# A change to a kernel

A Trainium2 kernel in Tile. Each change is traced through the code before it is run; then its result is given, and at the end why.

## The inputs

From the reference program:

~~~python
D_MODEL = 1024
BATCH = 1
SEQ = 128
DEPTH = 4
DEC_BATCH = 1
DEC_SEQ = 512
PAST_LEN = 128
GRID_W = 64
N_MIXERS = 4
N_DA = (DEPTH + 3) // 4
N_NA = (DEPTH + 2) // 4
N_GQ = (DEPTH + 1) // 4
N_HY = DEPTH // 4
Q_BLOCK = 128
D_FF = 4 * D_MODEL
DA_DH = 64
DA_HEADS = D_MODEL // (2 * DA_DH)
NA_DH = 64
NA_HEADS = D_MODEL // NA_DH
NA_WIN_ROWS = 8
NA_WIN_COLS = 16
GQ_DH = 64
GQ_HEADS = D_MODEL // GQ_DH
GQ_KV_HEADS = 4
GQ_GROUP = GQ_HEADS // GQ_KV_HEADS
HY_ORDER = 2
HY_SHORT = 3
HY_BANDS = 16
HY_EMB = 1 + 2 * HY_BANDS
HY_FFN = 64
HY_DECAY_MIN = 3.07
HY_DECAY_MAX = 15.35
ROPE_BASE = 10000.0
LN_EPS = 1e-5
RMS_EPS = 1e-6
DN_ALPHA = (2 * DEPTH) ** 0.25
DN_BETA = (8 * DEPTH) ** -0.25
NEG_INF = -1e30
kernel_name = "hybrid_diffusion_trunk_step"
_first_inputs = setup_inputs
_narrow_inputs = setup_inputs
~~~

The reference program's inputs, by name, type and shape:

~~~text
x_prompt: float32 [1, 128, 1024]
x_sample: float32 [1, 512, 1024]
c: float32 [1, 1024]
cache_da_k: float32 [1, 1, 128, 8, 128]
cache_da_v: float32 [1, 1, 128, 8, 128]
cache_na_k: float32 [1, 1, 128, 16, 64]
cache_na_v: float32 [1, 1, 128, 16, 64]
cache_gq_k: float32 [1, 1, 128, 4, 64]
cache_gq_v: float32 [1, 1, 128, 4, 64]
c_ctx: float32 [1024]
ada_w: float32 [4, 1024, 6144]
ada_b: float32 [4, 6144]
ln_g: float32 [4, 2, 1024]
ln_b: float32 [4, 2, 1024]
mlp_w1: float32 [4, 1024, 4096]
mlp_w2: float32 [4, 4096, 1024]
da_w_qkv: float32 [1, 1024, 3072]
da_w_o: float32 [1, 1024, 1024]
da_lambda: float32 [1, 4, 64]
da_subln_g: float32 [1, 128]
na_w_qkv: float32 [1, 1024, 3072]
na_w_o: float32 [1, 1024, 1024]
na_rel_bias: float32 [1, 16, 15, 31]
gq_w_qkv: float32 [1, 1024, 1536]
gq_w_o: float32 [1, 1024, 1024]
gq_q_norm: float32 [1, 64]
gq_k_norm: float32 [1, 64]
hy_w_in: float32 [1, 1024, 3072]
hy_short_w: float32 [1, 3, 3072]
hy_short_b: float32 [1, 3072]
hy_ffn_w1: float32 [1, 33, 64]
hy_ffn_b1: float32 [1, 64]
hy_ffn_w2: float32 [1, 64, 64]
hy_ffn_b2: float32 [1, 64]
hy_ffn_freq: float32 [1, 64]
hy_ffn_w3: float32 [1, 64, 4096]
hy_log_decay: float32 [1, 4096]
hy_filter_bias: float32 [1, 2, 1024]
hy_w_o: float32 [1, 1024, 1024]
~~~

## The kernel

This version passes the check below. Parts that the changes do not touch are left out, as marked.

~~~python
import math
from contextlib import ExitStack
import numpy as np
import concourse.bass as bass
import concourse.tile as tile
from concourse import mybir
from concourse._compat import with_exitstack
F32 = mybir.dt.float32
F32R = mybir.dt.float32r
AF = mybir.ActivationFunctionType
ALU = mybir.AluOpType
AX = mybir.AxisListType
PSUM = bass.MemoryType.PSUM
P = 128
D = 1024
KD = D // P
CTX = 128
LAT = 512
TOK = CTX + LAT
NT = TOK // P
HALF = TOK // 2
DFF = 4096
GRID_W = 64
ROWS = LAT // GRID_W
# ... lines 25 to 31 left out
LSZ = KD * TOK
# ... lines 33 to 40 left out
def pair_dims():
    lo = np.concatenate([np.arange(0, 16), np.arange(32, 48)])
    return lo, lo + 16
def pair_cols(base_a, base_b):
    lo, hi = pair_dims()
# ... lines 46 to 55 left out
def rope_angles():
# ... lines 57 to 60 left out
    col = (t % GRID_W).astype(np.float32)[None, :] * inv[:, None]
    return np.concatenate([row, col], 0).astype(np.float32)
def shape_constants():
# ... lines 64 to 74 left out
    head = (np.arange(P) // 32) % 2
    c["hmask"] = np.stack([np.where(head == 0, 0.125, 0.0), np.where(head == 1, 0.125, 0.0)], 1).astype(np.float32)
    c["hones"] = (head[:, None] == head[None, :]).astype(np.float32)
    qc = np.arange(P) // ROWS
    masks = []
    for b, lo in ((0, 0), (1, -8), (3, -16)):
        kc = lo + np.arange(2 * P) // ROWS
# ... lines 82 to 93 left out
    pos = np.zeros((P, NT), np.float32)
# ... lines 95 to 109 left out
def hy_times():
    e, cp, r = np.meshgrid(np.arange(2), np.arange(GRID_W // 2), np.arange(ROWS), indexing="ij")
    return (r * GRID_W + 2 * cp + e).reshape(4, P)
def dft_tables(t):
# ... lines 114 to 116 left out
    fwd = np.stack([np.cos(arg), np.sin(arg)], 2)
# ... lines 118 to 126 left out
def prepare(inp):
# ... lines 128 to 141 left out
    for nm, wq, cf in (("da", g["da_w_qkv"][0], da_cols), ("na", g["na_w_qkv"][0], na_cols)):
# ... lines 143 to 148 left out
    for nm, wo in (("da", g["da_w_o"][0]), ("na", g["na_w_o"][0]), ("gq", g["gq_w_o"][0]), ("hy", g["hy_w_o"][0])):
# ... lines 150 to 156 left out
    for nm in ("da", "na", "gq"):
# ... lines 158 to 160 left out
    kc = np.arange(3 * P) // ROWS - 16
    rk = np.arange(3 * P) % ROWS
    qc, rq = np.arange(P) // ROWS, np.arange(P) % ROWS
# ... lines 164 to 166 left out
    both = pair_cols(0, 64) % 64
# ... lines 168 to 183 left out
def finish(r):
    y = r["y"]
    out = [y[:CTX][None], y[CTX:][lat_inverse()][None]]
    for nm, cf, n in (("da", da_cols, 8), ("na", na_cols, 8), ("gq", lambda i: pair_cols(128 * i, 128 * i + 64), 2)):
        k = np.empty((P, n * P), np.float32)
        for j in range(n):
            k[:, cf(j)] = r[nm + "_ks"][j].T
        shp = {"da": (1, 1, P, 8, 128), "na": (1, 1, P, 16, 64), "gq": (1, 1, P, 4, 64)}[nm]
        out.append(k.reshape(shp))
        out.append(r[nm + "_vs"].reshape(shp))
    return tuple(out)
class Trunk:
    HL = 5
    RAW = 3
    NS = 16
    def __init__(self, ctx, tc, a, outs, layers):
        self.ctx, self.tc, self.nc, self.a, self.o, self.layers = ctx, tc, tc.nc, a, outs, layers
        e = ctx.enter_context
        self.base = e(tc.tile_pool(name="base", bufs=1))
        self.psum = e(tc.tile_pool(name="psum", bufs=1, space=PSUM))
        self.dram = e(tc.tile_pool(name="dram", bufs=1, space=bass.MemoryType.DRAM))
# ... lines 205 to 209 left out
        self.pending = None
        self.tn = 0
    def L(self, dt, name):
        return self.base.tile([P, LSZ], dt, tag="L", bufs=5, name=name)
    def S(self, dt, name, n=640):
        self.tn += 1
        return self.base.tile([P, n], dt, tag="S", bufs=self.NS, name=f"{name}{self.tn}")
    def small(self, n, name):
        self.tn += 1
        return self.base.tile([P, n], F32, tag="small", bufs=12, name=f"{name}{self.tn}")
    def scratch(self, n, name, bufs=2):
        self.tn += 1
        return self.scr.tile([P, n], F32, tag=name, bufs=bufs, name=f"{name}{self.tn}")
    def b1(self, shape, name):
        self.tn += 1
        return self.psum.tile(shape, F32, tag="b1", bufs=4, name=f"{name}{self.tn}")
    def b2(self, shape, name):
        self.tn += 1
        return self.psum.tile(shape, F32, tag="b2", bufs=2, name=f"{name}{self.tn}")
    def weight_order(self):
        out = []
        for l in self.layers:
            if l in (0, 1):
                nm = "da" if l == 0 else "na"
# ... lines 234 to 237 left out
            elif l == 2:
                nm = "gq"
                out += [("gq_v", 0), ("gq_v", 1)] + [("gq_qk", i) for i in range(10)]
            else:
                nm = "hy"
# ... lines 243 to 276 left out
    def mm3(self, ps, w, x, start, stop):
        mm = self.nc.tensor.matmul
        mm(ps, w[0], x[0], start=start, stop=False)
        mm(ps, w[0], x[1], start=False, stop=False)
        mm(ps, w[1], x[0], start=False, stop=stop)
# ... lines 282 to 288 left out
    def setup(self):
# ... lines 290 to 307 left out
        self.gs = b.tile([P, KD, 2], F32, name="gs")
        self.bs = b.tile([P, KD, 2], F32, name="bs")
# ... lines 310 to 320 left out
    def ada_gen(self, l, ahead):
        nc = self.nc
        steps = 3 * (KD + 1)
        bufs = [self.ada_load(l, i) for i in range(ahead)]
        ps = None
        for step in range(steps):
# ... lines 327 to 338 left out
            if k == KD:
                row = self.S(F32, "adarow", 512)
                nc.scalar.copy(row, ps)
                pt = self.b1([P, 4, P], "adat")
# ... lines 343 to 355 left out
            yield
    def load_gates(self, l, which):
        self.gate = []
        for s in range(2):
            for h in range(2):
                t = self.S(F32, "gate", 512)
                self.nc.sync.dma_start(t, self.gate_d[l, which, s:s + 1, h * 512:(h + 1) * 512].to_broadcast([P, 512]))
                self.gate.append(t)
    def load_ln(self, l, j, last=False):
        self.lng, self.lnb = [], []
        for h in range(2):
            for nm, dst in (("ln_g", self.lng), ("ln_b", self.lnb)):
                t = self.S(F32, nm, 512)
                self.nc.sync.dma_start(t, self.a[nm][l, j:j + 1, h * 512:(h + 1) * 512].to_broadcast([P, 512]))
                if not last:
                    self.nc.gpsimd.tensor_scalar(out=t, in0=t, scalar1=ALPHA, scalar2=None, op0=ALU.mult)
                dst.append(t)
    def residual(self, ps, t, q):
# ... lines 374 to 383 stand in the diff
        sc, sh = self.modt[ln % 2][:, base + 1], self.modt[ln % 2][:, base]
        g = self.lnt[:, l, j, 0, :].unsqueeze(2).to_broadcast([P, KD, 2])
        b = self.lnt[:, l, j, 1, :].unsqueeze(2).to_broadcast([P, KD, 2])
        nc.vector.scalar_tensor_tensor(out=self.gs, in0=sc, scalar=1.0, in1=g, op0=ALU.add, op1=ALU.mult)
        nc.vector.scalar_tensor_tensor(out=self.bs, in0=sc, scalar=1.0, in1=b, op0=ALU.add, op1=ALU.mult)
        nc.vector.tensor_add(self.bs, self.bs, sh)
    def new_h(self):
        self.hh = self.L(F32R, f"hh{self.tn}").rearrange("p (k t) -> p k t", k=KD)
        self.hl = self.L(F32R, f"hl_{self.tn}").rearrange("p (k t) -> p k t", k=KD)
    def ln_norm(self, t):
        nc = self.nc
        r = self.r[:, t]
        st = self.small(12, "st").rearrange("p (a b) -> p a b", a=2)
        for h in range(2):
            nc.vector.bn_stats(st[:, h], r[:, h * 512:(h + 1) * 512])
        mv = self.small(2, "mv")
        nc.vector.bn_aggr(mv, st)
        rs = self.small(2, "rs")
        nc.scalar.activation(rs[:, 0:1], mv[:, 1:2], AF.Sqrt, bias=self.eps[:, 0:1], scale=1.0)
# ... lines 403 to 409 stand in the diff
        pss = [self.b1([P, 4, P], "lnt") for _ in range(2)]
# ... lines 411 to 427 stand in the diff
            r = self.r[:, t, h * 512:(h + 1) * 512]
            nc.vector.tensor_mul(r, r, self.lng[h])
            nc.vector.tensor_add(r, r, self.lnb[h])
        nc.sync.dma_start(self.o["y"][t * P:(t + 1) * P, :], self.r[:, t])
    def flush(self):
        p, self.pending = self.pending, None
        if p:
            p()
    def sublayer_end(self, l, j, group, last=False):
        if not last:
            self.modulation(l, j)
# ... lines 439 to 452 stand in the diff
            ps = self.b1([P, 256], "wo")
            c = slice(t * P, (t + 1) * P)
            for kh in range(2):
                u = units[q, kh]
                for kk in range(4):
                    k = 4 * kh + kk
                    f = slice(kk * 256, (kk + 1) * 256)
                    self.mm3(ps, (oth[:, k, c], otl[:, k, c]), (u[:, 0, f], u[:, 1, f]), k == 0, k == KD - 1)
            self.residual(ps, t, q)
        split(0)
        self.load_gates(l, 0)
        for q in range(2):
            for kh in range(2):
                units[q, kh] = self.wget((nm + "_o", 2 * q + kh))
            for t in range(NT):
                if q == 0 and t + 1 < NT:
                    split(t + 1)
                group(t, q)
        self.load_ln(l, 0)
        for q in (2, 3):
            for kh in range(2):
                units[q, kh] = self.wget((nm + "_o", 2 * q + kh), ahead=1)
        self.sublayer_end(l, 0, lambda t, i: group(t, 2 + i))
    def mlp(self, l, nxt, last):
        nc = self.nc
        ada = self.ada_gen(nxt, 1) if nxt is not None else iter(())
        ff = {}
        done = [0, 0]
        def ada_step():
            done[0] += 1
            while done[1] < 27 * done[0] / 58:
                done[1] += 1
                next(ada, None)
        def evac(u, half_ps, f):
# ... lines 487 to 489 left out
            hi, lo = ff[u // 4][:, 0, u % 4], ff[u // 4][:, 1, u % 4]
# ... lines 491 to 499 left out
        def w1_first(u0):
            ts = [self.wget(("w1", l, u0))]
            pss = [self.b2([P, 2, 512], "w1")]
# ... lines 503 to 515 left out
        def w2_group(u, ch, q, t):
            ps = self.b1([P, 256], "w2")
            c = slice(t * P, (t + 1) * P)
            for kk in range(4):
                f = slice(kk * 256, (kk + 1) * 256)
                self.mm3(ps, (ff[ch][:, 0, kk, c], ff[ch][:, 1, kk, c]), (u[:, 0, f], u[:, 1, f]), kk == 0, kk == 3)
            self.residual(ps, t, q)
        for ch in range(8):
            ff[ch] = self.L(F32R, f"ff{ch}").rearrange("p (a f t) -> p a f t", a=2, f=4)
            if ch == 0:
                w1_first(0)
                rest = (2, 3)
                self.load_gates(l, 1)
            else:
                rest = range(4)
            for f in rest:
                w1_unit(4 * ch + f)
                ada_step()
            if ch == 0:
                continue
            for q in range(4):
                u = self.wget(("w2", l, 4 * (ch - 1) + q))
                for t in range(NT):
                    w2_group(u, ch - 1, q, t)
                ada_step()
        for _ in ada:
            pass
        self.load_ln(l, 1, last)
        units = [self.wget(("w2", l, 28 + q), ahead=1) for q in range(4)]
        def close(t, i):
            for q in (2 * i, 2 * i + 1):
                w2_group(units[q], 7, q, t)
        self.sublayer_end(l, 1, close, last)
    def v_gen(self, nm, gr, vv, chunks, state):
# ... lines 550 to 556 stand in the diff
            for k in range(KD):
                u, kk = us[k // 4], k % 4
                f = slice(kk * 256, (kk + 1) * 256)
                self.mm3(ps, (self.hh[:, k, c], self.hl[:, k, c]), (u[:, 0, f], u[:, 1, f]), k == 0, k == KD - 1)
                if k == 3:
                    yield 1310
            nc.scalar.copy(vv[:, chunks[t], :], ps)
            yield 1310
        nc.sync.dma_start(self.o[nm + "_vs"][:, gr * 256:(gr + 1) * 256], vv[:, chunks[0], :])
    def project(self, nm, i, x):
        t = self.wget((nm + "_qk", i))
        for half in range(2):
            ps = self.b1([P, HALF], "qk")
            yield from self.half_a(ps, t, half)
            self.nc.scalar.copy(x[:, half * HALF:(half + 1) * HALF], ps)
    def rope(self, x, cs):
        nc = self.nc
        sw = self.S(F32, "sw")
        nc.scalar.copy(sw[0:64], x[64:128])
        nc.scalar.copy(sw[64:128], x[0:64])
# ... lines 577 to 590 stand in the diff
            pads.append((hi, lo))
        return pads, cp
    def split(self, hi, lo, x):
        self.nc.scalar.copy(hi, x)
        self.nc.vector.tensor_sub(lo, x, hi.bitcast(F32))
    def softmax_stats(self, ps, m):
        self.nc.vector.tensor_reduce(m, ps, axis=AX.XY, op=ALU.max, negate=True)
    def transposed(self, pr, n):
# ... lines 599 to 601 left out
        while done < n:
            c = min(3, n - done)
            ps = self.b1([P, 3 * P], "ptp")
# ... lines 605 to 607 left out
            if c == 3:
                nc.scalar.copy(dst, ps[:, :c * P])
# ... lines 610 to 613 left out
    def run_units(self, units):
        st = {}
        n = len(units)
        feed = lambda: None
        for s in range(n + 3):
            opening = None
            if s < n:
                unit, opening, feed = units[s]
                if opening:
# ... lines 623 to 632 left out
    def o_split(self, o, gain=None, norm=None):
# ... lines 634 to 636 left out
        def split(t):
            if norm is not None:
                ov = o[:, t].rearrange("p (h d) -> p h d", h=8)
                nc.gpsimd.tensor_mul(ov, ov, norm[:, t].unsqueeze(2).to_broadcast([P, 8, P]))
            c = slice(t * P, (t + 1) * P)
            ps = self.b2([P, KD, P], "ot")
            for k in range(KD):
                nc.tensor.transpose(ps[:, k], o[:, t, k * P:(k + 1) * P], self.ident)
            hi, lo = oth[:, :, c], otl[:, :, c]
            if gain is None:
                nc.scalar.copy(hi, ps)
                nc.vector.tensor_sub(lo, ps, hi.bitcast(F32))
            else:
                nc.scalar.activation(hi, ps, AF.Copy, scale=gain)
                nc.vector.scalar_tensor_tensor(out=lo, in0=ps, scalar=gain, in1=hi.bitcast(F32), op0=ALU.mult, op1=ALU.subtract)
        return oth, otl, split
    def mixer_attn(self, l):
        nc, tc, a = self.nc, self.tc, self.a
        da = l == 0
        nm = "da" if da else "na"
        with tc.tile_pool(name=f"at{l}", bufs=1) as scr:
            self.scr = scr
            o = self.L(F32, f"o{l}").rearrange("p (t f) -> p t f", t=NT)
            vv = self.L(F32, f"vv{l}").rearrange("p (a c f) -> p a c f", a=2, c=10)
            def v_of(j):
                return vv[:, (j // 2) % 2]
            if da:
                cs = scr.tile([P, 2, TOK], F32, name="rope")
                nc.sync.dma_start(cs, a["rope"])
                ss = scr.tile([P, NT, 8], F32, name="ss")
                neglam = self.lam(scr)
                sub = scr.tile([P, 1], F32, name="sub")
                nc.sync.dma_start(sub, a["da_sub"])
                nc.vector.tensor_scalar(out=sub, in0=sub, scalar1=1.0 - LAM_INIT, scalar2=None, op0=ALU.mult)
                chunks = (0, 1, 2, 3, 4)
                cch = 5
            else:
                msk = scr.tile([P, 3, 256], F32, name="msk")
# ... lines 675 to 680 stand in the diff
                if j % 2 == 0:
                    v = vv[:, gr % 2]
                    nc.sync.dma_start(v[:, cch, :], a[nm + "_cv"][:, gr * 256:(gr + 1) * 256])
                    yield from self.v_gen(nm, gr, v, chunks, nm + "_vs")
                    if not da:
                        nc.sync.dma_start(v[0:64, 6:10, :], v[64:128, 1:5, :])
                        nc.sync.dma_start(v[64:128, 6:10, :], v[0:64, 2:6, :])
                q = self.S(F32, "q32")
                yield from self.project(nm, 2 * j, q)
                if da:
                    self.rope(q, cs)
                k = self.S(F32, "k32")
                ck = self.scratch(P, "ck")
                nc.sync.dma_start(ck, a[nm + "_ck"][j])
                yield from self.project(nm, 2 * j + 1, k)
                nc.sync.dma_start(self.o[nm + "_ks"][j], k[:, 0:CTX])
                if da:
                    self.rope(k, cs)
                heads[j] = {"q": q, "k": k, "ck": ck}
            def opening(j):
                for _ in preps[j]:
                    pass
                h = heads[j]
                k = h["k"]
                h["pads"], h["cp"] = self.q_pads(h["q"])
                h["kc"] = self.scratch(P, "kc")
                nc.vector.tensor_copy(h["kc"], k[:, 0:CTX])
                h["kh"], h["kl"] = self.S(F32R, "kh"), self.S(F32R, "kl")
                if da:
                    parts = ((0, LAT, k[:, CTX:]), (LAT, TOK, h["ck"]))
                else:
                    parts = ((0, 256, k[:, CTX:CTX + 256]), (256, 384, h["ck"]), (384, 640, k[:, CTX + 256:]))
                for c0, c1, src in parts:
                    self.split(h["kh"][:, c0:c1], h["kl"][:, c0:c1], src)
# ... lines 715 to 724 stand in the diff
                            break
                        debt[0] -= c
                if da:
                    us = [DaUnit(self, heads, v_of(j), o, j, i, neglam, ss) for i in range(4)]
                else:
                    us = [NaUnit(self, heads, v_of(j), o, j, h, i, msk) for h in range(2) for i in range(4)]
                cu = CtxUnit(self, heads, v_of(j)[:, 0], o, j, neglam if da else None, ss if da else None)
                us = us[:1] + [cu] + us[1:]
                for n, u in enumerate(us):
                    stream.append((u, (lambda j=j: opening(j)) if n == 0 else None, feed))
            self.run_units(stream)
            if da:
                nc.scalar.activation(ss, ss, AF.Sqrt, bias=self.eps[:, 1:2], scale=1.0 / 128)
                nc.vector.reciprocal(ss, ss)
            self.out_proj(l, nm, *(self.o_split(o, sub, ss) if da else self.o_split(o)))
    def lam(self, scr):
        nc = self.nc
        t = self.S(F32, "lamp", 256).rearrange("p (a b) -> p a b", a=4)
        nc.sync.dma_start(t.rearrange("p a b -> p (a b)"), self.a["da_lam"].to_broadcast([P, 256]))
        pr = self.S(F32, "lampr", 128).rearrange("p (a b) -> p a b", a=2)
        for i in range(2):
            nc.vector.tensor_mul(pr[:, i], t[:, 2 * i], t[:, 2 * i + 1])
        s = scr.tile([P, 2], F32, name="lams")
        nc.vector.tensor_reduce(s, pr, axis=AX.X, op=ALU.add)
        nc.scalar.activation(s, s, AF.Exp)
        out = scr.tile([P, 1], F32, name="neglam")
# ... lines 751 to 756 stand in the diff
        add = eng.tensor_add
        if i == 0:
            add(bm[:, 0:256], st[:, 128:384], msk[:, 0])
            eng.memset(bm[:, 256:384], 0.0)
        elif i == 1:
            add(bm[:, 0:192], st[:, 64:256], msk[:, 1, 0:192])
            eng.memset(bm[:, 192:320], 0.0)
            add(bm[:, 320:384], st[:, 256:320], msk[:, 1, 192:256])
        elif i == 2:
            add(bm[:, 0:64], st[:, 64:128], msk[:, 1, 0:64])
            eng.memset(bm[:, 64:192], 0.0)
            add(bm[:, 192:384], st[:, 128:320], msk[:, 1, 64:256])
        else:
            eng.memset(bm[:, 0:128], 0.0)
            add(bm[:, 128:384], st[:, 0:256], msk[:, 2])
        return bm
    def mixer_gq(self, l):
        nc, tc, a = self.nc, self.tc, self.a
        with tc.tile_pool(name=f"at{l}", bufs=1) as scr:
            self.scr = scr
            o = self.L(F32, f"o{l}").rearrange("p (t f) -> p t f", t=NT)
            vx = scr.tile([P, 6, 256], F32, name="gqv")
            hon = scr.tile([P, P], F32, name="hones")
            nc.sync.dma_start(hon, a["hones"])
            gg = scr.tile([P, 4], F32, name="gqg")
            nc.sync.dma_start(gg, a["gq_g"])
            cs = [self.S(F32, "rope") for _ in range(2)]
# ... lines 784 to 786 left out
            for _ in self.v_gen("gq", 0, vx, (0, 1, 2, 3, 4), "gq_vs"):
                pass
            qa = self.L(F32, "qall").rearrange("p (k t) -> p k t", k=KD)
# ... lines 790 to 797 left out
            late = []
            def tail(i, x, sq):
# ... lines 800 to 803 left out
                nc.scalar.activation(rs.rearrange("p (a b) -> p a b", a=2), ps[:, :, :HALF], AF.Sqrt, bias=self.eps[:, 1:2], scale=1.0 / 64)
# ... lines 805 to 807 left out
                nc.scalar.copy(sw[0:64], x[64:128])
                nc.scalar.copy(sw[64:128], x[0:64])
# ... lines 810 to 812 left out
                if i >= 2:
                    nc.vector.tensor_mul(qa[:, i - 2], x, rs)
# ... lines 815 to 817 left out
                kcs[i] = scr.tile([P, P], F32, name=f"kc{i}")
                nc.vector.tensor_copy(kcs[i], x[:, 0:CTX])
                ck = self.scratch(P, "ck")
                nc.sync.dma_start(ck, a["gq_ck"][i])
                kh, kl = self.S(F32R, "kh"), self.S(F32R, "kl")
                self.split(kh[:, 0:LAT], kl[:, 0:LAT], x[:, CTX:])
                self.split(kh[:, LAT:], kl[:, LAT:], ck)
                kk[i] = (kh, kl)
            for i in range(10):
                x = self.S(F32, "x32")
                sq = self.S(F32, "sq")
                for _ in self.project("gq", i, x):
                    pass
                nc.scalar.activation(sq, x, AF.Square)
                late.append((i, x, sq))
                if len(late) > 1:
# ... lines 834 to 841 stand in the diff
                us = [GqUnit(self, heads, vx, o, j, h, i) for h in range(2) for i in range(4)]
# ... lines 843 to 854 stand in the diff
            n = int(np.prod(src.shape[1:]))
            flat = src.rearrange("p a b c -> p (a b c)") if len(src.shape) == 4 else (
                src.rearrange("p a b -> p (a b)") if len(src.shape) == 3 else src.rearrange("p a b c d -> p (a b c d)"))
            for c in range(0, n, 512):
                w = min(512, n - c)
                t = self.S(F32, "dftin", 512)
                nc.sync.dma_start(t[:, :w], flat[:, c:c + w])
                self.split(hi[:, at + c:at + c + w], lo[:, at + c:at + c + w], t[:, :w])
            out[nm] = (hi[:, at:at + n], lo[:, at:at + n])
            at += n
        return out
    def sine(self, x):
        nc = self.nc
        self.tn += 1
# ... lines 869 to 874 left out
        nc.vector.tensor_scalar(out=v, in0=x, scalar1=1.0 / TWO_PI, scalar2=None, op0=ALU.mult)
        nc.vector.tensor_scalar(out=v, in0=v, scalar1=magic, scalar2=None, op0=ALU.add)
        nc.vector.tensor_scalar(out=v, in0=v, scalar1=-magic, scalar2=None, op0=ALU.add)
        for c in (c1, c2, c3):
            nc.vector.scalar_tensor_tensor(out=x, in0=v, scalar=-c, in1=x, op0=ALU.mult, op1=ALU.add)
        nc.vector.tensor_scalar(out=x, in0=x, scalar1=3.1415925, scalar2=-3.1415925, op0=ALU.min, op1=ALU.max)
        nc.scalar.activation(x, x, AF.Sin)
    def hy_filters(self, feed):
        nc, a = self.nc, self.a
        self.h_d = self.dram.tile([2, 4, 2, P, 4, 256], F32, name="h_d")
        self.hc_d = self.dram.tile([2, 4, P, 2, 256], F32, name="hc_d")
        tabs = self.dft_load(("hyfwd", "hyfwdc"))
        fwd = [t.rearrange("p (a b c) -> p a b c", a=4, b=2) for t in tabs["hyfwd"]]
        fwc = [t.rearrange("p (a b) -> p a b", a=2) for t in tabs["hyfwdc"]]
        with self.tc.tile_pool(name="hyf", bufs=1) as scr:
            hid = scr.tile([P, TOK], F32, name="hid")
            nc.vector.memset(hid, 0.0)
            pos = scr.tile([P, NT], F32, name="hypos")
            nc.sync.dma_start(pos, a["hypos"])
            hb = scr.tile([64, 3], F32, name="hyb")
            nc.sync.dma_start(hb, a["hy_b"])
            w12 = scr.tile([P, 2, 64], F32, name="hyw12")
# ... lines 897 to 902 left out
            for i in range(2):
                ps = self.b2([P, 2, 512], "hid")
                for h in range(2):
                    nc.tensor.matmul(ps[0:64, h, :HALF], w12[:, i], x[:, h * HALF:(h + 1) * HALF], start=True, stop=True)
                nc.vector.tensor_scalar(out=hid[0:64].rearrange("p (a b) -> p a b", a=2), in0=ps[0:64, :, :HALF], scalar1=hb[:, i:i + 1], scalar2=hb[:, 2:3], op0=ALU.add, op1=ALU.mult)
                self.sine(hid[0:64])
                x = hid
                feed()
            ha, hb2 = self.S(F32R, "ha"), self.S(F32R, "hb")
# ... lines 912 to 982 stand in the diff
            for ct in range(2):
                t = self.wget(("hy_in", self.wi_hy), ahead=1)
                self.wi_hy += 1
                u = self.S(F32, "u")
                for half in range(2):
                    if half and self.pending:
                        self.flush()
                    ps = self.b1([P, HALF], "hyin")
                    yield from self.half_a(ps, t, half)
                    nc.scalar.copy(u[:, half * HALF:(half + 1) * HALF], ps)
# ... lines 993 to 995 left out
    def hy_conv(self, x, u, w):
        nc = self.nc
        w0, w1, w2, b = (w[:, i:i + 1] for i in range(4))
        def acc(dst, src, wt):
            nc.vector.scalar_tensor_tensor(out=dst, in0=src, scalar=wt, in1=dst, op0=ALU.mult, op1=ALU.add)
        ul = u[:, CTX:].rearrange("p (c e r) -> p e c r", e=2, r=ROWS)
        xl = x[:, CTX:].rearrange("p (e c r) -> p e c r", e=2, r=ROWS)
        for e in range(2):
            nc.scalar.activation(xl[:, e], ul[:, e], AF.Identity, bias=b, scale=w1)
        nc.scalar.activation(x[:, 0:CTX], u[:, 0:CTX], AF.Identity, bias=b, scale=w1)
# ... lines 1006 to 1014 left out
    def hy_order(self, gr, o, zin, gates, natural, tabs, work, feed):
        nc = self.nc
        fwd, inv, fwc, ivc = tabs
        hs = self.base.tile([P, 2, 1024], F32, tag="hl", bufs=self.HL, name=f"hs{self.tn}")
        nc.sync.dma_start(hs, self.h_d[o, gr].rearrange("k p j c -> p k (j c)"))
        hs = hs.rearrange("p k (q s c) -> p k q s c", q=2, s=2)
# ... lines 1021 to 1037 left out
        py = [self.b1([P, 2, 256], "py") for _ in range(2)]
# ... lines 1039 to 1044 left out
        for kt in range(2):
            kc = slice(kt * P, kt * P + P)
# ... lines 1047 to 1082 left out
        ps = self.b1([P, 2, 256], "zfc")
# ... lines 1084 to 1101 left out
    def mixer_hy(self, l):
        nc, a = self.nc, self.a
        with self.tc.tile_pool(name=f"hy{l}", bufs=1) as scr:
# ... lines 1105 to 1118 left out
            fwd = [t.rearrange("p (a b c) -> p a b c", a=4, b=2) for t in tb["hyfwd"]]
            inv = [t.rearrange("p (a b c d) -> p a b c d", a=2, b=2, c=2) for t in tb["hyinv"]]
            fwc = [t.rearrange("p (a b) -> p a b", a=2) for t in tb["hyfwdc"]]
# ... lines 1122 to 1126 left out
            debt = [0.0]
            for g in range(4):
                for o in range(2):
                    stop = (g, 2) if o == 0 else (g + 1, 0)
                    def feed(ns):
                        debt[0] += ns
                        while debt[0] > 0 and stop + (1,) not in xs:
                            c = next(gen, None)
                            if c is None:
                                break
                            debt[0] -= c
# ... lines 1138 to 1155 left out
    def start(self):
# ... lines 1157 to 1159 left out
        bufs = self.L(F32, "adaw0")
# ... lines 1161 to 1168 left out
        for _ in ada:
# ... lines 1170 to 1182 left out
    def run(self):
        tc = self.tc
        self.start()
        for n, l in enumerate(self.layers):
# ... lines 1187 to 1193 left out
            with tc.tile_pool(name=f"mlp{l}", bufs=1) as scr:
# ... lines 1195 to 1197 left out
class Unit:
    def score_mm(self, ps, q, kh, kl, cols):
        mm = self.k.nc.tensor.matmul
        qh, ql = q
# ... lines 1202 to 1204 left out
class GqUnit(Unit):
    def __init__(self, k, heads, v, o, j, h, i):
# ... lines 1207 to 1209 left out
        self.vcol = slice(kv * 64, kv * 64 + 64)
        self.head = gq_heads(j)[h]
    def scores(self):
        k, hd = self.k, self.heads[self.j]
        ps = k.b2([P, 2, 512], "s")
        self.score_mm(ps, hd["pads"][self.h], hd["kh"], hd["kl"], FULL)
        m = k.small(2, "m")
        k.softmax_stats(ps[:, :, :HALF], m[:, 0:1])
        e = k.S(F32, "e")
        k.nc.scalar.activation(e.rearrange("p (a b) -> p a b", a=2), ps[:, :, :HALF], AF.Exp, bias=m[:, 0:1], scale=1.0, accum_out=m[:, 1:2])
# ... lines 1220 to 1223 left out
    def values(self, st):
        pt, m = st
        k, nc = self.k, self.k.nc
        ps = k.b1([P, 64], "pv")
        for c in range(5):
            nc.tensor.matmul(ps, pt[:, c * P:(c + 1) * P], self.v[:, 1 + c, self.vcol], start=c == 0, stop=c == 4)
        r = k.small(2, "ri")
        nc.vector.reciprocal(r[:, 0:1], m[:, 1:2])
        nc.vector.tensor_scalar(out=self.o[:, 1 + self.i, self.head * 64:self.head * 64 + 64], in0=ps, scalar1=r[:, 0:1], scalar2=None, op0=ALU.mult)
FULL = [((slice(None), h, slice(0, HALF)), slice(h * HALF, (h + 1) * HALF)) for h in range(2)]
class NaUnit(Unit):
    START = (0, 64, 192, 256)
    CHUNK = (1, 6, 7, 3)
    def __init__(self, k, heads, v, o, j, h, i, msk):
        self.k, self.heads, self.v, self.o, self.j, self.h, self.i, self.msk = k, heads, v, o, j, h, i, msk
        self.qs = slice(i * P, (i + 1) * P)
        self.head = 2 * j + h
# ... lines 1241 to 1250 stand in the diff
        m = k.small(4, "m")
        e = k.S(F32, "e", 384)
        nc.vector.tensor_tensor_reduce(out=e, in0=ps[:, 0, 0:384], in1=bm, op0=ALU.add, op1=ALU.max, scale=1.0, scalar=-3.0e38, accum_out=m[:, 2:3])
        nc.vector.tensor_scalar(out=m[:, 0:1], in0=m[:, 2:3], scalar1=-1.0, scalar2=None, op0=ALU.mult)
        nc.scalar.activation(e, e, AF.Exp, bias=m[:, 0:1], scale=1.0, accum_out=m[:, 1:2])
        return e, m
# ... lines 1257 to 1259 left out
    def values(self, st):
        pt, m = st
        k, nc = self.k, self.k.nc
        ps = k.b1([P, 64], "pv")
        for c in range(3):
            nc.tensor.matmul(ps, pt[:, c * P:(c + 1) * P], self.v[:, self.CHUNK[self.i] + c, self.vcol], start=c == 0, stop=c == 2)
        r = k.small(2, "ri")
        nc.vector.reciprocal(r[:, 0:1], m[:, 1:2])
        nc.vector.tensor_scalar(out=self.o[:, 1 + self.i, self.head * 64:self.head * 64 + 64], in0=ps, scalar1=r[:, 0:1], scalar2=None, op0=ALU.mult)
def da_combine(nc, e0, e1, m, neglam):
    nc.vector.reciprocal(m[:, 4:6], m[:, 2:4])
    nc.vector.tensor_mul(m[:, 5:6], m[:, 5:6], neglam)
    nc.vector.tensor_scalar(out=e1, in0=e1, scalar1=m[:, 5:6], scalar2=None, op0=ALU.mult)
# ... lines 1273 to 1279 stand in the diff
        self.k, self.heads, self.v, self.o, self.j, self.i, self.neglam, self.ss = k, heads, v, o, j, i, neglam, ss
        self.qs = slice(i * P, (i + 1) * P)
        self.vcol = slice((j % 2) * P, (j % 2) * P + P)
    def scores(self):
        k, nc, hd = self.k, self.k.nc, self.heads[self.j]
        m = k.small(6, "m")
        es = []
        for h in range(2):
            ps = k.b2([P, 2, 512], "s")
            self.score_mm(ps, hd["pads"][h], hd["kh"], hd["kl"], FULL)
            k.softmax_stats(ps[:, :, :HALF], m[:, h:h + 1])
            e = k.S(F32, "e")
            nc.scalar.activation(e.rearrange("p (a b) -> p a b", a=2), ps[:, :, :HALF], AF.Exp, bias=m[:, h:h + 1], scale=1.0, accum_out=m[:, 2 + h:3 + h])
            es.append(e)
# ... lines 1294 to 1297 left out
    def values(self, pt):
        k, nc = self.k, self.k.nc
        ps = k.b1([P, P], "pv")
# ... lines 1301 to 1303 left out
class CtxUnit(Unit):
    def __init__(self, k, heads, v, o, j, neglam, ss, gq=False):
        self.k, self.heads, self.v, self.o, self.j, self.neglam, self.ss, self.gq = k, heads, v, o, j, neglam, ss, gq
    def scores(self):
        k, nc, hd = self.k, self.k.nc, self.heads[self.j]
        ps = k.b1([P, 2, P], "sc")
        for h in range(2):
            nc.tensor.matmul(ps[:, h], hd["cp"][:, h], hd["kc"], start=True, stop=True)
# ... lines 1312 to 1325 left out
    def values(self, st):
# ... lines 1327 to 1333 left out
        ps = k.b1([P, 2, 64], "pv")
        for h in range(2):
            if self.gq:
                head, vc = gq_heads(j)[h], (2 * (j // 4) + h) * 64
            else:
                head, vc = 2 * j + h, ((2 * j + h) % 4) * 64
# ... lines 1340 to 1357 left out
~~~

## The check

Each version is built for the chip and then run in the instruction-level simulator with its race detector on. The run must end, and the outputs must be finite and agree with the reference within bounds. A version can fail by a data race, a semaphore race, a deadlock, NaN or inf, wrong values, a read of memory that it has not written, or a refusal by the build. The simulator fills memory that was never written with NaN and refuses most reads of bytes that still belong to an earlier tile. Tile gives a tile its slot at its first write; tiles of one tag take their slots in the order in which the code first writes them, while other ready work may be reordered; a deadlock over slots is found when the kernel is built.

## Change 1, to the kernel above

~~~diff
--- before.py
+++ after.py
@@ -374,10 +374,10 @@
         nc = self.nc
         s = 0 if t == 0 else 1
         self.tn += 1
-        tmp = self.base.tile([P, 256], F32, tag="gtmp", bufs=2, name=f"gtmp{self.tn}")
+        tmp = self.base.tile([P, 256], F32, tag="gtmp", bufs=3, name=f"gtmp{self.tn}")
         nc.vector.tensor_mul(tmp, ps, self.gate[2 * s + q // 2][:, (q % 2) * 256:(q % 2) * 256 + 256])
         rv = self.r[:, t, q * 256:(q + 1) * 256]
-        nc.vector.tensor_add(rv, rv, tmp)
+        nc.gpsimd.tensor_add(rv, rv, tmp)
     def modulation(self, l, j):
         nc = self.nc
         ln, base = (l, 2) if j == 0 else (l + 1, 0)
@@ -403,7 +403,7 @@
         nc.vector.reciprocal(rs[:, 0:1], rs[:, 0:1])
         nc.vector.scalar_tensor_tensor(out=rs[:, 1:2], in0=mv[:, 0:1], scalar=-1.0, in1=rs[:, 0:1], op0=ALU.mult, op1=ALU.mult)
         nc.scalar.activation(r, r, AF.Identity, bias=rs[:, 1:2], scale=rs[:, 0:1])
-    def ln_out(self, t):
+    def ln_out(self, t, between=None):
         nc = self.nc
         s = 0 if t == 0 else 1
         c = slice(t * P, (t + 1) * P)
@@ -411,17 +411,25 @@
         for k in range(KD):
             nc.tensor.transpose(pss[k // 4][:, k % 4], self.r[:, t, k * P:(k + 1) * P], self.ident)
         for h in range(2):
+            if h and between:
+                between()
             x = self.S(F32, "h32", 512).rearrange("p (a b) -> p a b", a=4)
             for i in range(4):
                 k = 4 * h + i
-                nc.scalar.activation(x[:, i], pss[h][:, i], AF.Identity, bias=self.bs[:, k, s:s + 1], scale=self.gs[:, k, s:s + 1])
+                b, g = self.bs[:, k, s:s + 1], self.gs[:, k, s:s + 1]
+                if i < 3:
+                    nc.scalar.activation(x[:, i], pss[h][:, i], AF.Identity, bias=b, scale=g)
+                else:
+                    nc.vector.tensor_scalar(out=x[:, i], in0=pss[h][:, i], scalar1=g, scalar2=b, op0=ALU.mult, op1=ALU.add)
             f = slice(4 * h, 4 * h + 4)
             nc.scalar.copy(self.hh[:, f, c], x)
             nc.vector.tensor_sub(self.hl[:, f, c], x, self.hh[:, f, c].bitcast(F32))
-        for h in range(2):
-            r = self.r[:, t, h * 512:(h + 1) * 512]
-            nc.gpsimd.tensor_mul(r, r, self.lng[h])
-            nc.gpsimd.tensor_add(r, r, self.lnb[h])
+    def ln_residual(self):
+        for t in range(NT):
+            for h in range(2):
+                r = self.r[:, t, h * 512:(h + 1) * 512]
+                self.nc.gpsimd.tensor_mul(r, r, self.lng[h])
+                self.nc.gpsimd.tensor_add(r, r, self.lnb[h])
     def ln_final(self, t):
         nc = self.nc
         for h in range(2):
@@ -439,14 +447,18 @@
             self.new_h()
         for t in range(NT):
             group(t, 0)
+            group(t, 1)
             if t and not last:
-                self.ln_out(t - 1)
-            group(t, 1)
-            self.ln_norm(t)
+                self.ln_out(t - 1, lambda t=t: self.ln_norm(t))
+            else:
+                self.ln_norm(t)
             if last:
                 self.ln_final(t)
         if not last:
-            self.pending = lambda: self.ln_out(NT - 1)
+            def rest():
+                self.ln_out(NT - 1)
+                self.ln_residual()
+            self.pending = rest
     def out_proj(self, l, nm, oth, otl, split):
         units = {}
         def group(t, q):
@@ -550,7 +562,7 @@
         nc = self.nc
         us = [self.wget((nm + "_v", 2 * gr + kh)) for kh in range(2)]
         for t in range(NT):
-            if t == 3 and self.pending:
+            if t == 2 and self.pending:
                 self.flush()
             ps = self.b1([P, 256], "v")
             c = slice(t * P, (t + 1) * P)
@@ -577,14 +589,14 @@
         nc.vector.tensor_mul(x, x, cs[:, 0])
         nc.vector.tensor_mul(sw, sw, cs[:, 1])
         nc.vector.tensor_add(x, x, sw)
-    def q_pads(self, x):
+    def q_pads(self, x, room=None):
         nc = self.nc
         lat = slice(CTX, TOK)
         pads = []
-        cp = self.scratch(256, "qc", 1).rearrange("p (a b) -> p a b", a=2)
+        cp = (self.scratch(256, "qc", 1) if room is None else self.S(F32, "qc", 256)).rearrange("p (a b) -> p a b", a=2)
         for h in range(2):
             m = self.hmask[:, h:h + 1]
-            hi, lo = self.S(F32R, "qh", 512), self.S(F32R, "ql", 512)
+            hi, lo = (room[:, 2 * h], room[:, 2 * h + 1]) if room is not None else (self.S(F32R, "qh", 512), self.S(F32R, "ql", 512))
             nc.scalar.activation(hi, x[:, lat], AF.Copy, scale=m)
             nc.vector.scalar_tensor_tensor(out=lo, in0=x[:, lat], scalar=m, in1=hi.bitcast(F32), op0=ALU.mult, op1=ALU.subtract)
             nc.vector.tensor_scalar(out=cp[:, h], in0=x[:, 0:CTX], scalar1=m, scalar2=None, op0=ALU.mult)
@@ -675,6 +687,8 @@
                 nc.sync.dma_start(msk, a["namask"])
                 chunks = (0, 1, 2, 4, 5)
                 cch = 3
+                self.strips = {}
+                self.na_strip(0)
             heads = {}
             def prep(j):
                 gr = j // 2
@@ -715,10 +729,11 @@
             preps = [prep(j) for j in range(8)]
             stream = []
             for j in range(8):
+                n_units = 5 if da else 9
                 def feed(j=j, debt=[0.0]):
                     if j == 7:
                         return
-                    debt[0] += 5200 if da else 2600
+                    debt[0] += (27000 if (j + 1) % 2 == 0 else 13500) / n_units
                     while debt[0] > 0:
                         c = next(preps[j + 1], None)
                         if c is None:
@@ -751,6 +766,9 @@
         nc.vector.tensor_sub(out, s[:, 1:2], s[:, 0:1])
         nc.vector.tensor_scalar(out=out, in0=out, scalar1=-LAM_INIT, scalar2=None, op0=ALU.add)
         return out
+    def na_strip(self, head):
+        self.strips[head] = self.scratch(384, "strip")
+        self.nc.sync.dma_start(self.strips[head], self.a["na_bias"][head])
     def na_bias(self, st, msk, i):
         bm = self.S(F32, "bm", 384)
         eng = self.nc.gpsimd
@@ -834,8 +852,9 @@
                     tail(*late.pop(0))
             tail(*late.pop(0))
             heads = {}
+            room = self.L(F32R, "qroom")[:, 0:4096].rearrange("p (a b c) -> p a b c", a=2, b=4)
             def opening(j):
-                pads, cp = self.q_pads(qa[:, j])
+                pads, cp = self.q_pads(qa[:, j], room[:, j % 2])
                 heads[j] = {"pads": pads, "cp": cp, "kh": kk[j // 4][0], "kl": kk[j // 4][1], "kc": kcs[j // 4]}
             stream = []
             for j in range(8):
@@ -843,12 +862,17 @@
                 cu = CtxUnit(self, heads, vx[:, 0], o, j, None, None, gq=True)
                 us = us[:1] + [cu] + us[1:]
                 for n, u in enumerate(us):
-                    stream.append((u, (lambda j=j: opening(j)) if n == 0 else None, lambda: None))
+                    stream.append((u, None, (lambda j=j: opening(j + 1)) if n == 4 and j < 7 else lambda: None))
+            opening(0)
             self.run_units(stream)
             self.out_proj(l, "gq", *self.o_split(o))
     def dft_load(self, names):
         nc = self.nc
-        hi, lo = self.L(F32R, f"dfth{self.tn}"), self.L(F32R, f"dftl{self.tn}")
+        if sum(int(np.prod(self.a[nm].shape[1:])) for nm in names) * 2 <= LSZ:
+            both = self.L(F32R, f"dft{self.tn}")
+            hi, lo = both[:, 0:LSZ // 2], both[:, LSZ // 2:LSZ]
+        else:
+            hi, lo = self.L(F32R, f"dfth{self.tn}"), self.L(F32R, f"dftl{self.tn}")
         out, at = {}, 0
         for nm in names:
             src = self.a[nm]
@@ -912,71 +936,86 @@
             nc.scalar.copy(hb2, hid)
             nc.scalar.copy(ha[0:64], hid[0:64])
             nc.vector.tensor_sub(ha[64:128], hid[0:64], hb2[0:64].bitcast(F32))
-            for o in range(2):
-                for ch in range(2):
-                    self.hy_filter_chunk(scr, o, ch, (ha, hb2), pos, fwd, fwc, feed)
-    def hy_filter_chunk(self, scr, o, ch, hid, pos, fwd, fwc, feed):
+            ab = [self.L(F32R, f"ab{i}")[:, 0:4096].rearrange("p (l t c) -> p l t c", l=2, t=4) for i in range(2)]
+            chunks = [(o, g) for o in range(2) for g in range(4)]
+            todo = []
+            for n, (o, g) in enumerate(chunks):
+                hyc = self.hy_filter_taps(o, g, (ha, hb2), pos, ab[n % 2], todo)
+                todo.append(self.hy_filter_dft(o, g, ab[n % 2], hyc, fwd, fwc))
+                for _ in range(3):
+                    feed()
+            for f in todo:
+                for _ in f:
+                    pass
+    def hy_filter_taps(self, o, g, hid, pos, ab, todo):
         nc, a = self.nc, self.a
-        col = slice(ch * 512, ch * 512 + 512)
-        w3, ex = [], []
+        w = self.S(F32, "w3", 512)
+        e = self.S(F32, "ld", 512)
         for d in range(2):
-            c = (2 * o + d) * D + ch * 512
-            w = self.S(F32, "w3", 512)
+            c = (2 * o + d) * D + g * 256
             for h in range(2):
-                nc.sync.dma_start(w[64 * h:64 * h + 64], a["hy_w3"][:, c:c + 512])
-            wh, wl = self.S(F32R, "w3h", 512), self.S(F32R, "w3l", 512)
-            self.split(wh, wl, w)
-            e = self.S(F32, "ld", 512)
-            nc.sync.dma_start(e, a["hy_ld"][0:1, c:c + 512].to_broadcast([P, 512]))
-            nc.scalar.activation(e, e, AF.Exp)
-            w3.append((wh, wl))
-            ex.append(e)
-        fb = self.S(F32, "fb", 512)
-        nc.sync.dma_start(fb[0:1], a["hy_fb"][o:o + 1, col])
-        big = [self.L(F32R, f"ab{i}_{self.tn}")[:, 0:4096].rearrange("p (s t c) -> p s t c", s=2, t=4) for i in range(2)]
-        small = [[self.S(F32R, "abc", 512) for i in range(2)] for s in range(2)]
+                nc.sync.dma_start(w[64 * h:64 * h + 64, d * 256:(d + 1) * 256], a["hy_w3"][:, c:c + 256])
+            nc.sync.dma_start(e[:, d * 256:(d + 1) * 256], a["hy_ld"][0:1, c:c + 256].to_broadcast([P, 256]))
+        fb = self.S(F32, "fb", 256)
+        nc.sync.dma_start(fb[0:1], a["hy_fb"][o:o + 1, g * 256:(g + 1) * 256])
+        nc.scalar.activation(e, e, AF.Exp)
+        wh, wl = self.S(F32R, "w3h", 512), self.S(F32R, "w3l", 512)
+        self.split(wh, wl, w)
+        hyc = [self.S(F32R, "abc", 512) for _ in range(2)]
+        late = []
+        def finish(t, v):
+            hi, lo = (hyc[0], hyc[1]) if t == 0 else (ab[:, 0, t - 1], ab[:, 1, t - 1])
+            self.split(hi, lo, v)
         for t in range(NT):
-            ps = self.b2([P, 2, 512], "filt")
-            g = []
-            for d in range(2):
-                for i in range(2):
-                    nc.tensor.matmul(ps[:, d], hid[i][:, t * P:(t + 1) * P], w3[d][i], start=i == 0, stop=i == 1)
-                w = self.S(F32, "win", 512)
-                nc.scalar.activation(w, ex[d], AF.Exp, scale=pos[:, t:t + 1])
-                nc.vector.tensor_mul(w, w, ps[:, d])
-                g.append(w)
-            first = t in (0, 1)
-            if first:
-                nc.vector.memset(g[1][0:1], 0.0)
-            for s in range(2):
-                v = self.S(F32, "ab", 512)
-                nc.gpsimd.tensor_tensor(out=v, in0=g[0], in1=g[1], op=ALU.add if s == 0 else ALU.subtract)
-                if first and s == 0:
-                    nc.vector.tensor_add(v[0:1], v[0:1], fb[0:1])
-                hi, lo = (small[s][0], small[s][1]) if t == 0 else (big[0][:, s, t - 1], big[1][:, s, t - 1])
-                self.split(hi, lo, v)
-            feed()
+            ps = self.b1([P, 512], "filt")
+            c = slice(t * P, (t + 1) * P)
+            nc.tensor.matmul(ps, hid[0][:, c], wh, start=True, stop=False)
+            nc.tensor.matmul(ps, hid[1][:, c], wl, start=False, stop=True)
+            win = self.S(F32, "win", 512)
+            nc.scalar.activation(win, e, AF.Exp, scale=pos[:, t:t + 1])
+            nc.vector.tensor_mul(win, win, ps)
+            if t in (0, 1):
+                nc.vector.memset(win[0:1, 256:512], 0.0)
+                nc.vector.tensor_add(win[0:1, 0:256], win[0:1, 0:256], fb[0:1])
+            v = self.S(F32, "ab", 512)
+            nc.gpsimd.tensor_add(v[:, 0:256], win[:, 0:256], win[:, 256:512])
+            nc.gpsimd.tensor_sub(v[:, 256:512], win[:, 0:256], win[:, 256:512])
+            late.append((t, v))
+            if len(late) > 1:
+                finish(*late.pop(0))
+            if todo and next(todo[0], True):
+                todo.pop(0)
+        finish(*late.pop(0))
+        while todo:
+            for _ in todo.pop(0):
+                pass
+        return hyc
+    def hy_filter_dft(self, o, g, ab, hyc, fwd, fwc):
+        nc = self.nc
         for kt in range(2):
             kc = slice(kt * P, kt * P + P)
-            for s in range(2):
-                ps = self.b2([P, 2, 512], "hs")
-                for par in range(2):
+            ps = self.b2([P, 2, 512], "hs")
+            for par in range(2):
+                for s in range(2):
                     for h in range(2):
                         i = 2 * par + h
-                        self.mm3(ps[:, par], (fwd[0][:, i, s, kc], fwd[1][:, i, s, kc]), (big[0][:, s, i], big[1][:, s, i]), h == 0, h == 1)
-                od = self.S(F32, "od", 512)
-                nc.scalar.copy(od, ps[:, 1])
-                for q in range(2):
-                    r = self.S(F32, "hout", 512)
-                    nc.vector.tensor_tensor(out=r, in0=ps[:, 0], in1=od, op=ALU.add if q == 0 else ALU.subtract)
-                    nc.sync.dma_start(self.h_d[o, 2 * ch:2 * ch + 2, kt, :, 2 * q + s, :].rearrange("g p c -> p g c"), r.rearrange("p (g c) -> p g c", g=2))
-            feed()
+                        x = slice(s * 256, s * 256 + 256)
+                        self.mm3(ps[:, par, x], (fwd[0][:, i, s, kc], fwd[1][:, i, s, kc]), (ab[:, 0, i, x], ab[:, 1, i, x]), h == 0, h == 1)
+                yield
+            od = self.S(F32, "od", 512)
+            nc.scalar.copy(od, ps[:, 1])
+            for q in range(2):
+                r = self.S(F32, "hout", 512)
+                nc.vector.tensor_tensor(out=r, in0=ps[:, 0], in1=od, op=ALU.add if q == 0 else ALU.subtract)
+                nc.sync.dma_start(self.h_d[o, g, kt, :, 2 * q:2 * q + 2, :], r.rearrange("p (s c) -> p s c", s=2))
+        ps = self.b1([P, 512], "hsc")
         for s in range(2):
-            ps = self.b1([P, 512], "hsc")
-            self.mm3(ps, (fwc[0][:, s], fwc[1][:, s]), (small[s][0], small[s][1]), True, True)
-            r = self.S(F32, "hout", 512)
-            nc.scalar.copy(r, ps)
-            nc.sync.dma_start(self.hc_d[o, 2 * ch:2 * ch + 2, :, s, :].rearrange("g p c -> p g c"), r.rearrange("p (g c) -> p g c", g=2))
+            x = slice(s * 256, s * 256 + 256)
+            self.mm3(ps[:, x], (fwc[0][:, s], fwc[1][:, s]), (hyc[0][:, x], hyc[1][:, x]), True, True)
+        r = self.S(F32, "hout", 512)
+        nc.scalar.copy(r, ps)
+        nc.sync.dma_start(self.hc_d[o, g].rearrange("p s c -> p (s c)"), r)
+        yield
     def hy_in_gen(self, parts, xs):
         nc = self.nc
         for gr, p in parts:
@@ -1241,10 +1280,9 @@
         self.vcol = slice((self.head % 4) * 64, (self.head % 4) * 64 + 64)
     def scores(self):
         k, nc, hd = self.k, self.k.nc, self.heads[self.j]
-        if self.i == 0:
-            hd["strip", self.h] = k.scratch(384, "strip")
-            nc.sync.dma_start(hd["strip", self.h], k.a["na_bias"][self.head])
-        bm = k.na_bias(hd["strip", self.h], self.msk, self.i)
+        if self.i == 0 and self.head + 1 < 16:
+            k.na_strip(self.head + 1)
+        bm = k.na_bias(k.strips[self.head], self.msk, self.i)
         ps = k.b2([P, 2, 512], "s")
         s0 = self.START[self.i]
         self.score_mm(ps, hd["pads"][self.h], hd["kh"], hd["kl"], [((slice(None), 0, slice(0, 384)), slice(s0, s0 + 384))])
@@ -1273,7 +1311,7 @@
     nc.vector.scalar_tensor_tensor(out=e0, in0=e0, scalar=m[:, 4:5], in1=e1, op0=ALU.mult, op1=ALU.add)
 def da_out(k, ps, o, ss, t, j):
     k.nc.vector.tensor_copy(o[:, t, j * P:(j + 1) * P], ps)
-    junk = k.scratch(P, "junk")
+    junk = k.scratch(P, "junk", 1)
     k.nc.scalar.activation(junk, ps, AF.Square, accum_out=ss[:, t, j:j + 1])
 class DaUnit(Unit):
     def __init__(self, k, heads, v, o, j, i, neglam, ss):
~~~

### Trace

1. The hunks in order.
 - `residual`: `gtmp` bufs 2 to 3, and the add moves to gpsimd.
 - `ln_out`: a `between` callback; every fourth block goes to vector; the `lng`/`lnb` scaling moves to `ln_residual`.
 - `sublayer_end`: both groups come first, then `ln_out(t-1)` with `ln_norm(t)` inside; `pending` becomes `rest`.
 - `v_gen`: flush at t == 2.
 - `q_pads`: an optional `room`.
 - NA: strips loaded one head ahead.
 - `feed`: new debts.
 - GQ: `qroom` (tag L), with openings moved to feed n == 4.
 - `dft_load`: one L tile when small.
 - Hyena filters: rewritten in 256-column chunks with a generator for the DFT.
 - `junk`: bufs 1.

2. `nc.gpsimd.tensor_add(rv, rv, tmp)`: `rv` and `tmp` are SBUF. The PSUM operand `ps` stays with the vector multiply, which respects the Trainium skill's PSUM page on GpSimd having no access. Each Q7 core reads only its own partitions here, and Tile orders vector against gpsimd. Space: gtmp grows by 1024 B and `junk` gives back 512 B in DA. The total cannot be formed from the printed lines.

3. `sublayer_end` by hand, not last.
 - t=0: groups 0 and 1, then `ln_norm(0)`.
 - t=1: groups, transposes of r[:,0], block h=0, `ln_norm(1)`, block h=1.
 - t=4: `ln_out(3)` with `ln_norm(4)` inside.
 - Then `rest`: `ln_out(4)`, followed by scaling of all five chunks.
 Does any read of r want the scaled value before that? Groups of chunk t touch only chunk t, and the next residual comes after the flush: attention residuals follow `v_gen`, and `w2_group` begins at ch 1. The transposes read unscaled r, as before, because the scaling is emitted after them. `w1_first`'s flush and `start` are in omitted lines.
 Lifetime of `lng`: its last reader was already in the pending closure, so S pressure does not grow.

4. The vector block reads `pss[h][:, 3]` while scalar reads blocks 0 to 2 of the same bank. Can they collide? Tile's same-bank tracking serialises two engines on one tensor. The operands are one PSUM input and two fp32 `[P,1]` scalars from `gs` and `bs`, so legal. The values match: in·g + b. All four blocks of `x` are written before `copy(hh, x)`.

5. Flush at t == 2: `v_gen` at t reads hh columns of chunk t, and `rest` writes chunk 4. It is emitted before t=2, ahead of the t=4 read, and before that trip's `ps` is taken, so two `lnt` slots of b1 are obtainable.

6. NA strips. `na_strip(0)` runs after `self.scr = scr`. Head 0, i=0 loads strip 1; head 1, i=0 loads strip 2 into strip 0's slot, whose last reader (head 0, i=3) is already emitted. Head 15 loads none. Each strip is fully written, 384 columns, before `na_bias(k.strips[self.head]...)`.
 Feed: (27000 or 13500)/n_units only paces the generator; `for _ in preps[j]: pass` finishes any remainder before use.

7. GQ room: 4096 = 2·4·512, so `room[:, j % 2]` is [P,4,512] and each pad is [P,512], matching the 512 latent columns. At j=0, `opening(0)` fills half 0. Feed n=4 of j=0 fills half 1. Feed n=4 of j=1 rewrites half 0; are any j=0 reads still to be emitted? All nine j=0 scores precede j=1's units in the stream, so no. At j=7 the feed is empty. `heads[j+1]` exists four units before its first use. How often `run_units` calls a feed is omitted; a repeat would recompute the same bytes.
 L slots: hh, hl, o, qall and qroom make five, with r, allocated in omitted lines, not counted. `oth`/`otl` come after the projections have released hh and hl. If r also used this tag, o, first written in `values`, would take a slot that hh or hl gave up after the projections, and `otl` would still not block, since qall and qroom are finished before `otl` in code order.
 `qc` adds S tiles but removes eight pads over two openings, so S pressure falls.

8. `dft_load`: hyfwd has 4·2·256 = 2048 and hyfwdc 2·128 = 256, totalling 2304. Doubled that is 4608 ≤ 5120. Each half holds 2560, so no overlap between hi and lo.

9. Filter taps. w columns d·256 and rows 64h are all written by four DMAs; e is written by two. c reaches at most 3·1024 + 768 + 256 = 4096, in bounds. `ab`: 2·4·512, t = 1..4 go to index 0..3, and t=0 goes to `hyc`. `finish` trails by one and is called once more after the loop, so all five are written.
 Suspicion: fb was added only to the sum, while `tensor_add(win[0:1, 0:256], ..., fb[0:1])` now reaches the difference as well. The difference is multiplied by s=1, the `np.sin(arg)` table. Row 0 of chunk 1 has e=0, cp=0, r=0 in `hy_times`, that is time 0, and chunk 0's row 0 is context time 0. The arg line is omitted; for an angle proportional to time the sine is 0 and the term vanishes. This closes on that form.

10. Generator: `hy_filter_dft` yields None four times in the kt/par loops and once at the end, five yields against five taps; `while todo` exhausts it. Thus dft(n-1) ends inside taps(n), and taps(n+1) may rewrite ab[(n-1)%2]. The last one is drained in `hy_filters`.
 S live at peak: ha, hb2, e, wh, wl, two hyc, two old hyc, one v, od, two hout = 13, and 13 also at t=0/1 with fb, win and two v. That is below 16; the old code reached 13 plus two windows and one `ab`.
 b2: one hs tile at a time, which leaves one of the two slots. L: dft, two ab and adaw0 stay within five.
 Feeds fall from 28 to 24 in the chunks; `for _ in ada` in `start` takes the rest.

11. DFT accumulation: within a bank, s=0 (h=0,1) completes before s=1 starts. The Trainium skill's PSUM page says a first matmul clears bits, not data, so the finished s=0 columns survive. In `hsc` the two halves are likewise sequential. Outputs: r as (s c) goes to rows 2q:2q+2 of `h_d[o, g, kt]`, the old 2q+s; `hc_d[o, g]` is [P,2,256], matching 512.

12. Weighing: no certain fault was met. The riskiest new access is the fb bias entering the difference, closed by the sine table at time 0 from `hy_times`. Next is the ab reuse, closed by `while todo`. What remains open is the SBUF total and the omitted callers of `ln_out` and the flush. The forecast is a pass.

Verdict before the run: it passes the check (chance of passing: 77 in 100).

### Result

The version passed the check.

## Why change 1 passed

A near version produced NaN or inf:

~~~text
NonfiniteError: h_d_87 has 262144 nan elements, 100%
~~~

From that version to this one:

~~~diff
--- before.py
+++ after.py
@@ -984,5 +984,5 @@
             if len(late) > 1:
                 finish(*late.pop(0))
-            if todo and next(todo[0], None) is None:
+            if todo and next(todo[0], True):
                 todo.pop(0)
         finish(*late.pop(0))
~~~

The break shown is in the line that decides when a filter generator leaves `todo`. `hy_filter_dft` uses bare `yield`, so a live generator hands back None. `next(todo[0], True)` is therefore falsy while work remains and True only on exhaustion.

Each generator yields four times in the `kt`/`par` loops and once at the end. Five taps emit all of it, and `while todo` finishes the generator before its `ab` tile is written again.

The near version's `next(todo[0], None) is None` is true at the first yield. The generator is popped after the matmuls of kt=0, par=0, before any `dma_start` to `h_d` or `hc_d`. Only the last chunk, still in `todo` when `hy_filters` drains it, would be written.

The message's 262144 elements equal 2·128·4·256, one `h_d[o, gr]` block as `hy_order` loads it; the message does not name the block, likely the first one read. The deciding rule comes from the code and Python's `next`; the NaN fill of unwritten memory comes from the stated check.

On a chip. No chip run of this version is shown, and a pass in the simulator leaves that open.

The trace in hindsight. The forecast was right. Step 10 decided it: "five yields against five taps; `while todo` exhausts it", and recounting gives 4 + 1 yields and five taps. It never quoted the pop condition, though, where the near version broke, and step 12 ranked the `fb` term and the `ab` reuse instead.

Left-out lines or guesses carried parts of step 7 (how often `run_units` calls a feed), step 9 (the `arg` line), and step 10 (the L count with `adaw0`). For the simulator the result settles the `fb` term in the difference within the bounds, the slot counts and the open SBUF total.

To carry over. When emission moves into a generator stepped from another loop, check what its bare `yield` returns against the default and test in `next`, and confirm that it is dropped only after its last write has been emitted.
